# Softmax-denominator reciprocal buffers shared by both heads of a pair, with new reuse waits in the attention stage

A Trainium2 kernel in raw Bass, reviewed for correctness before it was run.

## The reference

~~~python
import jax, jax.numpy as jnp
from jax import lax
import numpy as np
D_MODEL = 1024
BATCH = 1
SEQ = 2048
DEPTH = 1
DEC_BATCH = 1
DEC_SEQ = 64
PAST_LEN = 128
CHUNK = 64
MIX_WIDTH = D_MODEL
ATTN_WIDTH = MIX_WIDTH // 2
POOL_WIDTH = MIX_WIDTH - ATTN_WIDTH
HEAD_DIM = 64
N_HEADS = ATTN_WIDTH // HEAD_DIM
POOL_WINDOWS = (2, 4, 8, 16)
N_POOL_GROUPS = len(POOL_WINDOWS)
POOL_GROUP = POOL_WIDTH // N_POOL_GROUPS
POOL_HIST = max(POOL_WINDOWS) - 1
Q_BLOCK = 128
EPS = 1e-6
IN_COLS = 4 * ATTN_WIDTH + N_HEADS + 2 * POOL_WIDTH
kernel_name = "fox_pool_hybrid_stream_step"
def rmsnorm(x, g):
    xf = x.astype(jnp.float32)
    y = xf * lax.rsqrt(jnp.mean(xf * xf, axis=-1, keepdims=True) + EPS)
    return (y * g.astype(jnp.float32)).astype(x.dtype)
def ada_terms(c, w_ada, b_ada):
    m = jax.nn.silu(c) @ w_ada + b_ada
    shift, scale, gate = jnp.split(m, 3, axis=-1)
    return shift, scale, gate
def project(x, c, norm_g, w_ada, b_ada, w_in, b_f):
    shift, scale, gate = ada_terms(c, w_ada, b_ada)
    h = rmsnorm(x, norm_g) * (1.0 + scale[:, None, :]) + shift[:, None, :]
    p = h @ w_in
    B, L, _ = p.shape
    A = ATTN_WIDTH
    q = p[..., 0:A].reshape(B, L, N_HEADS, HEAD_DIM)
    k = p[..., A:2 * A].reshape(B, L, N_HEADS, HEAD_DIM)
    v = p[..., 2 * A:3 * A].reshape(B, L, N_HEADS, HEAD_DIM)
    ag = p[..., 3 * A:4 * A]
    o = 4 * A
    logf = jax.nn.log_sigmoid(p[..., o:o + N_HEADS].astype(jnp.float32) + b_f.astype(jnp.float32))
    o += N_HEADS
    u = p[..., o:o + POOL_WIDTH]
    pg = p[..., o + POOL_WIDTH:o + 2 * POOL_WIDTH]
    return q, k, v, ag, logf, u, pg, gate
def fox_prompt(q, k, v, logf):
    B, L, H, dh = q.shape
    nb = L // Q_BLOCK
    Ft = jnp.cumsum(logf, axis=1).transpose(0, 2, 1)
    qb = q.reshape(B, nb, Q_BLOCK, H, dh).transpose(1, 0, 2, 3, 4)
    Fb = Ft.reshape(B, H, nb, Q_BLOCK).transpose(2, 0, 1, 3)
    kpos = jnp.arange(L)
    sc = 1.0 / np.sqrt(dh).astype(np.float32)
    def blk(args):
        qi, Fi, i = args
        qpos = i * Q_BLOCK + jnp.arange(Q_BLOCK)
        s = jnp.einsum('bqhd,bkhd->bhqk', qi, k, preferred_element_type=jnp.float32) * sc
        s = s + (Fi[:, :, :, None] - Ft[:, :, None, :])
        s = jnp.where(kpos[None, :] <= qpos[:, None], s, -jnp.inf)
        pr = jax.nn.softmax(s, axis=-1)
        return jnp.einsum('bhqk,bkhd->bqhd', pr.astype(v.dtype), v)
    out = lax.map(blk, (qb, Fb, jnp.arange(nb)))
    return out.transpose(1, 0, 2, 3, 4).reshape(B, L, H * dh)
def fox_sample(q, k_new, v_new, logf_new, cache_k, cache_v, cache_logf):
    B, L, H, dh = q.shape
    P = cache_k.shape[1]
    k = jnp.concatenate([cache_k.astype(k_new.dtype), k_new], axis=1)
    v = jnp.concatenate([cache_v.astype(v_new.dtype), v_new], axis=1)
    lf = jnp.concatenate([cache_logf.astype(jnp.float32), logf_new], axis=1)
    Ft = jnp.cumsum(lf, axis=1).transpose(0, 2, 1)
    sc = 1.0 / np.sqrt(dh).astype(np.float32)
    s = jnp.einsum('bqhd,bkhd->bhqk', q, k, preferred_element_type=jnp.float32) * sc
    s = s + (Ft[:, :, P:, None] - Ft[:, :, None, :])
    qpos = P + jnp.arange(L)
    kpos = jnp.arange(P + L)
    s = jnp.where(kpos[None, :] <= qpos[:, None], s, -jnp.inf)
    pr = jax.nn.softmax(s, axis=-1)
    return jnp.einsum('bhqk,bkhd->bqhd', pr.astype(v.dtype), v).reshape(B, L, H * dh)
def pool_mix(u_ext, start_pos, w_pool, pool_scale):
    B, E, C = u_ext.shape
    L = E - POOL_HIST
    uf = u_ext.astype(jnp.float32)
    cs = jnp.concatenate([jnp.zeros((B, 1, C), jnp.float32), jnp.cumsum(uf, axis=1)], axis=1)
    hi = cs[:, POOL_HIST + 1:POOL_HIST + 1 + L]
    pos = start_pos + jnp.arange(L)
    means = []
    for g, w in enumerate(POOL_WINDOWS):
        sl = slice(g * POOL_GROUP, (g + 1) * POOL_GROUP)
        lo = cs[:, POOL_HIST + 1 - w:POOL_HIST + 1 - w + L, sl]
        cnt = jnp.minimum(pos + 1, w).astype(jnp.float32)[None, :, None]
        means.append((hi[..., sl] - lo) / cnt)
    d = (jnp.concatenate(means, axis=-1) - uf[:, POOL_HIST:]).astype(u_ext.dtype)
    d = d.reshape(B, L, N_POOL_GROUPS, POOL_GROUP)
    y = jnp.einsum('blgc,gcd->blgd', d, w_pool).reshape(B, L, C)
    return y * pool_scale
def merge(x, attn, ag, pool, pg, gate, w_out):
    z = jnp.concatenate([attn * jax.nn.silu(ag), pool * jax.nn.silu(pg)], axis=-1)
    return x + gate[:, None, :] * (z @ w_out)
def setup_inputs(seed: int = 0) -> dict:
    key = jax.random.key(seed)
    ks = jax.random.split(key, 20)
    f32 = jnp.float32
    D = D_MODEL
    nrm = lambda k, s: jax.random.normal(k, s, f32)
    return {
        "x_prompt": nrm(ks[0], (BATCH, SEQ, D)),
        "x_sample": nrm(ks[1], (DEC_BATCH, DEC_SEQ, D)),
        "c_prompt": nrm(ks[2], (BATCH, D)),
        "c_sample": nrm(ks[3], (DEC_BATCH, D)),
        "cache_k": nrm(ks[4], (DEPTH, DEC_BATCH, PAST_LEN, N_HEADS, HEAD_DIM)),
        "cache_v": nrm(ks[5], (DEPTH, DEC_BATCH, PAST_LEN, N_HEADS, HEAD_DIM)),
        "cache_logf": jax.nn.log_sigmoid(nrm(ks[6], (DEPTH, DEC_BATCH, PAST_LEN, N_HEADS)) + 2.0),
        "state_pool": nrm(ks[7], (DEPTH, DEC_BATCH, POOL_HIST, POOL_WIDTH)),
        "norm_g": 1.0 + 0.05 * nrm(ks[8], (DEPTH, D)),
        "w_ada": 0.3 * D ** -0.5 * nrm(ks[9], (DEPTH, D, 3 * D)),
        "b_ada": 0.02 * nrm(ks[10], (DEPTH, 3 * D)),
        "w_in": D ** -0.5 * nrm(ks[11], (DEPTH, D, IN_COLS)),
        "b_f": 0.1 * nrm(ks[12], (DEPTH, N_HEADS)),
        "w_pool": POOL_GROUP ** -0.5 * nrm(ks[13], (DEPTH, N_POOL_GROUPS, POOL_GROUP, POOL_GROUP)),
        "pool_scale": 1.0 + 0.1 * nrm(ks[14], (DEPTH, POOL_WIDTH)),
        "w_out": MIX_WIDTH ** -0.5 * nrm(ks[15], (DEPTH, MIX_WIDTH, D)),
        "final_g": 1.0 + 0.05 * nrm(ks[16], (D,)),
    }
def reference(x_prompt, x_sample, c_prompt, c_sample, cache_k, cache_v, cache_logf, state_pool,
              norm_g, w_ada, b_ada, w_in, b_f, w_pool, pool_scale, w_out, final_g):
    xp, xs = x_prompt, x_sample
    past = cache_k.shape[2]
    kp_l, vp_l, fp_l, pp_l, ks_l, vs_l, fs_l, ps_l = [], [], [], [], [], [], [], []
    for l in range(DEPTH):
        q, k, v, ag, logf, u, pg, gate = project(xp, c_prompt, norm_g[l], w_ada[l], b_ada[l], w_in[l], b_f[l])
        attn = fox_prompt(q, k, v, logf)
        u_ext = jnp.pad(u, ((0, 0), (POOL_HIST, 0), (0, 0)))
        pool = pool_mix(u_ext, 0, w_pool[l], pool_scale[l])
        xp = merge(xp, attn, ag, pool, pg, gate, w_out[l])
        kp_l.append(k); vp_l.append(v); fp_l.append(logf); pp_l.append(u_ext[:, -POOL_HIST:])
        q, k, v, ag, logf, u, pg, gate = project(xs, c_sample, norm_g[l], w_ada[l], b_ada[l], w_in[l], b_f[l])
        attn = fox_sample(q, k, v, logf, cache_k[l], cache_v[l], cache_logf[l])
        u_ext = jnp.concatenate([state_pool[l].astype(u.dtype), u], axis=1)
        pool = pool_mix(u_ext, past, w_pool[l], pool_scale[l])
        xs = merge(xs, attn, ag, pool, pg, gate, w_out[l])
        ks_l.append(k); vs_l.append(v); fs_l.append(logf); ps_l.append(u_ext[:, -POOL_HIST:])
    y_prompt = rmsnorm(xp, final_g)
    y_sample = rmsnorm(xs, final_g)
    k_prompt = jnp.stack(kp_l); v_prompt = jnp.stack(vp_l)
    logf_prompt = jnp.stack(fp_l); pool_prompt = jnp.stack(pp_l)
    k_sample = jnp.stack(ks_l); v_sample = jnp.stack(vs_l)
    logf_sample = jnp.stack(fs_l); pool_sample = jnp.stack(ps_l)
    return (y_prompt, y_sample, k_prompt, v_prompt, logf_prompt, pool_prompt,
            k_sample, v_sample, logf_sample, pool_sample)
_drawn_inputs = setup_inputs
def setup_inputs(seed=0):
    import zlib
    import numpy as np
    out = dict(_drawn_inputs(seed))
    spreads = {}
    factors = {'cache_k': 8.0, 'cache_v': 8.0, 'cache_logf': 8.0, 'state_pool': 8.0, 'pool_scale': 7.873}
    for name, (base, spread) in spreads.items():
        noise = np.random.default_rng([zlib.crc32(name.encode()), seed]).standard_normal(out[name].shape)
        drawn = base * np.exp(spread * noise) if base else spread * noise
        out[name] = __import__('jax').numpy.asarray(drawn.astype(out[name].dtype))
    for name, factor in factors.items():
        out[name] = (out[name] * factor).astype(out[name].dtype)
    return out
~~~

## The kernel before

This version passed the check below.

Parts that the change does not touch are left out, as marked.

~~~python
from contextlib import ExitStack
import concourse.bass as bass
from concourse import mybir
F32 = mybir.dt.float32
F32R = mybir.dt.float32r
BF16 = mybir.dt.bfloat16
ALU = mybir.AluOpType
ACT = mybir.ActivationFunctionType
AX = mybir.AxisListType.X
P = 128
D = 1024
KT = D // P
SEQ = 2048
DEC = 64
PAST = 128
HEADS = 8
DH = 64
PAIRS = HEADS // 2
GROUPS = 4
WINDOWS = (2, 4, 8, 16)
HIST = 15
A = 512
T = SEQ + DEC
TC = T + PAST
NQ = SEQ // P
EPS = 1e-6
SCALE = 1.0 / 8.0
MASKED = -1e30
CHUNKS = [(0, 512), (512, 512), (1024, 512), (1536, 288), (1824, 288)]
NCH = len(CHUNKS)
COL_Q, COL_K, COL_V, COL_AG, COL_F = 0, A, 2 * A, 3 * A, 4 * A
COL_U = COL_F + HEADS
COL_PG = COL_U + A
ROW_CP, ROW_CS, ROW_G, ROW_B, ROW_PS, NROWS = 0, 8, 16, 24, 48, 52
class Scope(ExitStack):
# ... lines 36 to 38 left out
    def sb(self, name, shape, dt=F32):
        return self.enter_context(self.nc.sbuf_tensor(f"{self.tag}_{name}", shape, dt))
    def ps(self, name, shape, dt=F32):
        return self.enter_context(self.nc.psum_tensor(f"{self.tag}_{name}", shape, dt))
    def sem(self, name):
        return self.enter_context(self.nc.semaphore(f"{self.tag}_{name}"))
# ... lines 45 to 59 left out
TILE_ORDER = ([("K", 0), ("Q", 0)] + [(kind, g) for g in range(GROUPS) for kind in ("U", "PG")]
              + [(kind, g) for g in range(1, PAIRS) for kind in ("Q", "K")] + [("AG", g) for g in range(PAIRS)])
TILES = [Tile(n, kind, g) for n, (kind, g) in enumerate(TILE_ORDER)]
TILE_CHUNKS = [Chunk(NCH * t.n + c, t, c) for t in TILES for c in range(NCH)]
NT = NQ + 1
PARTS = [(p * 512, 512) for p in range(4)] + [(SEQ, DEC)]
NP = len(PARTS)
U_DEC = HIST + SEQ
U_ALL = U_DEC + HIST + DEC
VC = A + HEADS
ACC_RING, M_RING, F_RING, ROW_RING, HL_RING, D_RING = 5, 3, 2, 2, 2, 2
# ... lines 71 to 97 left out
PROJECT_EVENTS = project_events()
# ... lines 99 to 103 left out
M_USES = uses(lambda kind, x: kind in ("cache", "state", "f_sum", "f_turn", "k_rows", "mix", "tails"), M_RING)
F_EV = {}
# ... lines 106 to 111 left out
F_USES = {key: Use(j, F_RING) for key, j in F_EV.items()}
HL_EV = {}
# ... lines 114 to 120 left out
HL_USES = {key: Use(j, HL_RING) for key, j in HL_EV.items()}
ROW_EV = {}
# ... lines 123 to 125 left out
ROW_USES = {key: Use(j, ROW_RING) for key, j in ROW_EV.items()}
SPLIT_CHUNKS = [ch.i for ch in TILE_CHUNKS if ch.tile.split]
PLAIN_CHUNKS = [ch.i for ch in TILE_CHUNKS if not ch.tile.split]
K_CHUNKS = [ch.i for ch in TILE_CHUNKS if ch.tile.kind == "K"]
FETCH_AT, QK_PARTS = NCH * 17, 10
FIRST_PAIR = ["cache"] + [ch.i for ch in TILE_CHUNKS if ch.tile.split and ch.tile.g == 0]
def load_qk(sp, dram, bufs, h, landed, which=range(QK_PARTS)):
# ... lines 133 to 141 left out
    for n in which:
        dst, src = parts[n]
        sp.dma_start(raw(dst), src).then_inc(landed, 16)
def stage_project(nc, io, keep, dram):
    ODD = [1.0 / n for n in (15, 13, 11, 9, 7, 5, 3)]
    NM = NT * HEADS
    HALF = A // 2
    V_HALF = ((0, HALF + HEADS), (HALF + HEADS, VC))
    GATE_AT = 3
    with Scope(nc, "prj") as s:
# ... lines 152 to 218 left out
        QUAD = [slice(32 * n, 32 * n + 2) for n in range(4)]
# ... lines 220 to 225 left out
        GATE_SLOT = (GATE_AT + 2) % 2
        ITEMS = NT + 1
# ... lines 228 to 305 left out
        def _(sp):
# ... lines 307 to 340 left out
            for kind, x in PROJECT_EVENTS:
# ... lines 342 to 365 left out
                elif kind == "f_turn":
                    sp.wait_ge(f_ok, 1)
                    sp.dma_start(io["logf_prompt"][0, 0].rearrange("(t p) h -> p t h", p=P), lf[:, 0:NQ, :]).then_inc(f_out, 16)
                    sp.dma_start(io["logf_sample"][0, 0], lf[0:DEC, NQ, :]).then_inc(f_out, 16)
                    sp.wait_ge(f_part, 5)
                    m_wait(sp, m_free, ("f_turn", 0), 1)
                    hi, (lo, nhi, nlo) = raw(fhi[:, :, :]), (fr[:, i, :, :] for i in range(3))
                    for r, (q, k) in enumerate(((hi, None), (None, nhi), (lo, None), (None, nlo))):
                        for name, x in (("fq", q), ("fk", k)):
                            src = one[:, :] if x is None else x[:, 0, :]
                            sp.dma_start(dram[f"{name}p"][r].rearrange("h (t p) -> (h t) p", p=P), src).then_inc(f_out, 16)
                            src = one[0:HEADS, 0:DEC] if x is None else x[0:HEADS, 1, 0:DEC]
                            sp.dma_start(dram[f"{name}d"][r, :, 0:DEC], src).then_inc(f_out, 16)
                        src = one[0:HEADS, :] if k is None else k[HEADS:2 * HEADS, 1, :]
                        sp.dma_start(dram["fkd"][r, :, DEC:DEC + PAST], src).then_inc(f_out, 16)
                elif kind == "k_rows":
                    use = ROW_USES["k_rows", x.i]
# ... lines 383 to 392 left out
                elif kind == "tails":
                    use = ROW_USES["tails", x]
                    m_wait(sp, m_free, ("tails", x), 1)
                    dst = io["pool_prompt"][0, 0] if x == 0 else io["pool_sample"][0, 0]
                    sp.dma_start(dst, row[use.slot][0:HIST, :]).then_inc(row_out[use.slot], 16)
            store_chunk(sp, TILE_CHUNKS[-1])
            sp.wait_ge(g_out, 64)
# ... lines 400 to 403 left out
        @block.gpsimd
        def _(pool):
            pool.memset(ident[:, :], 0.0).then_inc(const, 1)
            pool.memset(keep["mask"][:, :], 0.0).then_inc(const, 1)
            pool.memset(one[:, :], 1.0).then_inc(const, 1)
            pool.wait_ge(const, 3)
            pool.affine_select(out=ident[:, :], in_=ident[:, :], compare_op=ALU.not_equal, fill=1.0, base=0,
                               pattern=[[-1, P]], channel_multiplier=1).then_inc(const, 1)
            pool.affine_select(out=keep["mask"][:, :], in_=keep["mask"][:, :], compare_op=ALU.is_ge, fill=MASKED,
                               base=0, pattern=[[-1, P]], channel_multiplier=1).then_inc(const, 1)
            pool.affine_select(out=tri[:, :], in_=one[:, :], compare_op=ALU.is_ge, fill=0.0,
                               base=0, pattern=[[1, P]], channel_multiplier=-1).then_inc(const, 1)
            pool.wait_ge(const, 6)
            pool.tensor_copy(keep["identb"][:, :], ident[:, :]).then_inc(const, 1)
            pool.memset(fx[:, :, :], 0.0).then_inc(fill, 1)
            for g, w in enumerate(WINDOWS):
                for t in range(HIST + 1):
                    pool.memset(early[:, g, t:t + 1], w / min(t + 1, w)).then_inc(early_ok, 1)
            for t in range(NT):
                n = rows_of(t)
                pool.wait_ge(hi_ok, t + 1)
                pool.tensor_tensor(hlo[:, :, t * P:t * P + n], hf[:, t % 2, :].rearrange("p (k c) -> p k c", k=KT)[:, :, 0:n],
                                   raw(hhi[:, :, t * P:t * P + n]), ALU.subtract).then_inc(lo_ok, 1)
            for t in TILES:
                pool.wait_ge(wt_hi, t.n + 1)
                pool.tensor_tensor(wlo[t.n % 2][:, :, :], wraw[:, :, :], raw(whi[t.n % 2][:, :, :]),
                                   ALU.subtract).then_inc(wt_lo, 1)
        @block.tensor
        def _(pe):
# ... lines 433 to 492 left out
            for kind, x in PROJECT_EVENTS:
# ... lines 494 to 527 left out
                elif kind == "f_sum":
                    pe.wait_ge(f_ok, 2)
                    NF = NQ * HEADS
# ... lines 531 to 703 left out
        def _(dve):
            def stats(t):
# ... lines 706 to 709 left out
                dve.wait_ge(var, 2 * t + 1)
                dve.reciprocal(r[2], r[1]).then_inc(var, 1)
                dve.wait_ge(rs, t + 1)
                dve.tensor_scalar(r[4], r[3], r[3], r[1], ALU.mult, ALU.mult).then_inc(nr, 1)
# ... lines 714 to 739 left out
            def pool_part(g, p):
# ... lines 741 to 756 left out
                while n < win_n:
                    dst = bufs[0]
                    step(dve.tensor_tensor(dst[:, 2 * n - 1:end], src[:, 2 * n - 1:end], src[:, n - 1:end - n], ALU.add))
                    src, n, bufs = dst, 2 * n, bufs[::-1]
                if p == 0:
                    step(dve.tensor_tensor(src[:, HIST:HIST + win_n - 1], src[:, HIST:HIST + win_n - 1],
# ... lines 763 to 787 left out
            wide = [P, KT, 2]
            for n, (dst, bias) in enumerate(((keep["scale"], one_b[:, :]), (keep["shift"], cols[:, ROW_B:ROW_B + KT]))):
                for q in range(2):
                    ks = slice(4 * q, 4 * q + 4)
                    dve.tensor_tensor(dst[:, ks, :], ada[2 - 2 * n + q][:, 0:KT].rearrange("p (k w) -> p k w", w=2),
                                      bias[:, ks].unsqueeze(2).broadcast_to([P, 4, 2]), ALU.add).then_inc(ab, 1)
            dve.wait_ge(ab, 5)
# ... lines 795 to 831 left out
            step(dve.tensor_scalar(q, e, 2.0, None, ALU.add))
            step(dve.reciprocal(ax, q))
            step(dve.tensor_tensor(e, e, ax, ALU.mult))
            step(dve.tensor_tensor(sq_, e, e, ALU.mult))
# ... lines 836 to 844 left out
            for kind, x in PROJECT_EVENTS:
# ... lines 846 to 872 left out
                elif kind == "k_rows":
# ... lines 874 to 882 left out
                    last.then_inc(m_free, 1)
                elif kind == "pool":
                    if x == (0, 0):
                        dve.wait_ge(wp_in, 16)
# ... lines 887 to 917 left out
class Step:
    def __init__(self, index, head, groups):
        self.index, self.head, self.groups = index, head, groups
        self.rows = slice(4 * groups[0], 4 * groups[-1] + 4)
        self.pair, self.e = divmod(head, 2)
        self.blocks, self.pieces, self.units, self.outs = [], [], [], []
class Block:
# ... lines 925 to 940 left out
NR = NQ + 1
PIECE = 1024
STEP_GROUPS = ((0, 1), (2,), (3,))
NG = len(STEP_GROUPS)
STEPS = [Step(NG * h + n, h, groups) for h in range(HEADS) for n, groups in enumerate(STEP_GROUPS)]
BLOCKS, PIECES, UNITS, OUTS = [], [], [], []
# ... lines 947 to 955 left out
def plan(st):
    for c in st.groups:
# ... lines 958 to 964 left out
        if c == 0:
            put(BLOCKS, st.blocks, Block(st, NQ, DEC, SEQ, 0, SEQ, DEC + PAST, 0, 0, True))
            put(PIECES, st.pieces, Piece(st, c, NQ, DEC, 0, 0, DEC + PAST))
    for c in st.groups:
        out = put(OUTS, st.outs, Out(st, 512 * c, 512))
        for kt in key_tiles(c):
            put(UNITS, st.units, Unit(st, out, c, kt, kt * P, P, 512 * c, 512, max(0, kt - 4 * c) * P))
        if c == 0:
            out = put(OUTS, st.outs, Out(st, SEQ, DEC))
            put(UNITS, st.units, Unit(st, out, c, NQ + 1, DEC, PAST, SEQ, DEC, 0))
            put(UNITS, st.units, Unit(st, out, c, NQ, 0, DEC, SEQ, DEC, 0))
    for n, u in enumerate(st.units):
        u.first = n == 0 or st.units[n - 1].out is not u.out
# ... lines 978 to 985 left out
W_OUT = [Slice(k) for k in range(KT)]
S_RING, T_RING, W_RING, O_RING = 3, 3, 6, 2
LAST_PIECE = {u.i: max(p.i for p in u.step.pieces if p.c == u.c and (p.row == NQ) == u.dec and p.w0 <= u.w0) for u in UNITS}
ROW_END = {(b.step.index, b.row): b.i for b in BLOCKS if b.last}
NEVER = 1 << 40
class Plan:
    PRIORITY = {"PE": ("turn", "score", "value"), "ACT": ("out", "high", "exp", "w_high"), "DVE": ("low", "add", "score", "den", "w_low")}
    def __init__(self):
# ... lines 994 to 996 left out
        self.short = False
        self.tables = {"turn": UNITS, "value": UNITS, "high": UNITS, "low": UNITS, "out": OUTS, "add": OUTS, "exp": PIECES, "den": STEPS,
                       "w_high": W_OUT, "w_low": W_OUT}
    def at(self, what, i):
        return self.end.get((what, i), NEVER) if i >= 0 else 0
    def arrived(self, x, c):
        return 3000 + 700 * c if x.step.head == 0 else 0
    def ready(self, engine, kind, x):
        at = self.at
        if kind == "turn":
            return max(at("exp", LAST_PIECE[x.i]), at("low", x.i - T_RING))
        if kind == "value":
            return max(at("low", x.i), at("add", x.out.i - O_RING) if x.first else 0, self.arrived(x, x.c))
        if kind == "score" and engine == "PE":
            return at("copied", x.i - S_RING)
        if kind == "score":
            return max(at("score", x.i), at("turn", STEPS[x.step.index - 2].units[-1].i) if x.step.index >= 2 else 0)
        if kind == "high":
            return max(at("turn", x.i), at("value", x.i - W_RING))
        if kind == "exp":
            return at("copied", ROW_END[x.step.index, x.row])
        if kind == "out":
            return max(at("value", x.last_unit.i), at("add", x.i - O_RING))
        if kind == "low":
            return at("high", x.i)
        if kind == "add":
            return at("out", x.i)
        if kind == "w_high":
            return at("score", BLOCKS[-1].i)
        if kind == "w_low":
            return at("w_high", x.i)
        return at("exp", x.pieces[-1].i)
    def cost(self, engine, kind, x):
        if kind == "turn":
# ... lines 1031 to 1038 left out
        if kind in ("w_high", "w_low"):
            return (930 if kind == "w_high" else 1130), 150
        if kind == "den":
            return 300, 130
        return (165 if kind == "score" and x.last else 65) + 207 * (x.width if kind == "add" else x.n) // 200, 130
    def run(self):
        tables = {(e, k): self.tables.get(k, BLOCKS) for e, kinds in self.PRIORITY.items() for k in kinds}
        todo = sum(len(t) for t in tables.values())
        for _ in range(todo):
# ... lines 1048 to 1060 left out
            name = "copied" if (engine, kind) == ("DVE", "score") else kind
            self.end[name, x.index if kind == "den" else x.i] = begin + cost + latency
            self.next[engine, kind] = self.next.get((engine, kind), 0) + 1
            self.order[engine].append((kind, x))
        return self.order
ORDER = Plan().run()
def stage_finish(nc, io, keep, dram):
    KQ = DH + 4
    NB, NU, NO = len(BLOCKS), len(UNITS), len(OUTS)
    with Scope(nc, "att") as s:
# ... lines 1071 to 1073 left out
        qk = [keep["qk"], (s.sb("qa1", [P, T], F32R), s.sb("qb1", [KQ, T], F32R),
                           s.sb("ka1", [P, TC], F32R), s.sb("kb1", [KQ, TC], F32R))]
        qa, qb, ka, kb = ([x[n] for x in qk] for n in range(4))
        with Scope(nc, "gat") as a:
            gate = a.sb("gate", [P, 2, D])
            st_ = a.sb("st", [P, 6, NT])
        vt = [s.sb(f"vt{e}", [P, NQ + 2, P], F32R) for e in range(2)]
        SIZES = (4 * 512 + 4 * 1024 + DEC + PAST, 4 * 1536, 4 * SEQ)
        ARENA = SIZES[0] + SIZES[2]
        with Scope(nc, "zin") as a:
            zh = [a.sb(f"zh{n}", [P, KT, P], F32R) for n in range(2)]
            zl = [a.sb(f"zl{n}", [P, KT, P], F32R) for n in range(2)]
            xr = a.sb("xr", [P, 2, D])
            a.sb("gap", [P, ARENA - SIZES[2] - 6 * D])
            y = a.sb("y", [P, 2, D])
            o = a.sb("o", [P, 2, D])
            fg = a.sb("fg", [P, D])
            junk = a.sb("junk", [P, D], BF16)
        wts = s.sb("wts", [P, ARENA])
        whi = [s.sb(f"whi{n}", [P, 512], F32R) for n in range(W_RING)]
        wlo = [s.sb(f"wlo{n}", [P, 512], F32R) for n in range(W_RING)]
        top = s.sb("top", [P, 2, NR, 4])
        nm = s.sb("nm", [P, 2, NR])
        den = s.sb("den", [P, 2, NR, 2])
        rec = s.sb("rec", [P, 2, NG, 32])
        rec_t = s.sb("rec_t", [P, 2, NG, 32])
        tmp = s.sb("tmp", [P, 2, 512])
        att = s.sb("att", [P, T])
        rb = [s.sb(f"rb{n}", [P, 512]) for n in range(2)]
        ag = [s.sb(f"ag{n}", [P, 512]) for n in range(2)]
        zhi = [s.sb(f"zhi{n}", [P, 512], F32R) for n in range(2)]
        zlo = [s.sb(f"zlo{n}", [P, 512], F32R) for n in range(2)]
        sps = [s.ps(f"sps{n}", [P, 512]) for n in range(S_RING)]
        tps = [s.ps(f"tps{n}", [P, 512]) for n in range(T_RING)]
        ops = [s.ps(f"ops{n}", [P, 512]) for n in range(O_RING)]
        qk_in = [s.sem(f"qk_in{e}") for e in range(2)]
        v_in = [s.sem(f"v_in{e}") for e in range(2)]
        names = ("s_full", "s_free", "row_ok", "exp_ok", "t_full", "hi_ok", "lo_ok", "val_ok", "low_out", "out_ok",
                 "den_sum", "rec_zero", "rec_ok", "rect_ok", "g_mul", "g_hi", "g_z", "g_lo")
        (s_full, s_free, row_ok, exp_ok, t_full, hi_ok, lo_ok, val_ok, low_out, out_ok,
         den_sum, rec_zero, rec_ok, rect_ok, g_mul, g_hi, g_z, g_lo) = (s.sem(n) for n in names)
        rd_out, rb_in, z_out = ([s.sem(f"{n}{e}") for e in range(2)] for n in ("rd_out", "rb_in", "z_out"))
        QK, V = 16 * 10, 16 * 3
        NS, NRD = 5, 4 * NG
        v0_in = [s.sem(f"v0_in{c}") for c in range(4)]
        names = ("w_in", "w_hi", "w_lo", "p_in", "fg_in", "full0", "full1", "yg", "yr", "sq", "var", "rs", "nr", "o_ok",
                 "d_low", "yd", "var0", "o_half", "o_half2", "y_last")
        w_in, w_hi, w_lo, p_in, fg_in, full0, full1, yg, yr, sq, var, rs, nr, o_ok, \
            d_low, yd, var0, o_half, o_half2, y_last = (s.sem(f"f_{n}") for n in names)
        z_in = [s.sem(f"z_in{n}") for n in range(2)]
# ... lines 1124 to 1127 left out
        W = [P] * NQ + [DEC]
        TOKENS = [0, 1, NQ] + list(range(2, NQ))
        LAST_TILE = len(TOKENS) - 1
        wv = io["w_out"][0].rearrange("(k p) n -> p k n", p=P)
        LAST = NS * (PAIRS - 1)
        FIRST_UNITS = [next(u.i for u in UNITS if u.c == c) for c in range(4)]
# ... lines 1134 to 1136 left out
        def weights(st, row, w0, n):
            at = {0: 512 * row, 1: 4 * 512 + (row % 4) * 1024, 2: (row % 4) * 1536, 3: (row % 4) * 2048, 4: 4 * 512 + 4 * 1024}[row // 4]
            at += ARENA - SIZES[st.index % NG] if st.index % 2 else 0
            return wts[0:DEC if row == NQ else P, at + w0:at + w0 + n]
        def rows_done(st):
            return sum(sum(b.last for b in x.blocks) for x in STEPS[:st.index + 1])
        def gates(out):
            return NS * out.step.pair + out.i % NS
        def load_v(sp, h):
            e = h % 2
            v = dram["v"][:, :, bass.ts(h, P)]
            sp.dma_start(raw(vt[e][0:DEC, :, :]), v[:, 0:DEC].rearrange("t p c -> p t c")).then_inc(v_in[e], 16)
            for a, b in ((0, NQ), (NQ + 1, NQ + 2)):
                sp.dma_start(raw(vt[e][DEC:P, a:b, :]), v[a:b, DEC:P].rearrange("t p c -> p t c")).then_inc(v_in[e], 16)
        def load_first_v(eng, c):
            v = dram["v"][:, :, 0:P]
            eng.dma_start(raw(vt[0][:, 4 * c:4 * c + 4, :]), v[4 * c:4 * c + 4].rearrange("t p c -> p t c")).then_inc(v0_in[c], 16)
            if c == 0:
                eng.dma_start(raw(vt[0][0:DEC, NQ, :]), v[NQ, 0:DEC]).then_inc(v0_in[c], 16)
                eng.dma_start(raw(vt[0][:, NQ + 1, :]), v[NQ + 1]).then_inc(v0_in[c], 16)
        def rec_at(col):
            return 8 * P if col == SEQ else col + P * (col >= 8 * P)
        def rec_out(sp, st):
            sp.wait_ge(rect_ok, st.index + 1)
            h, e, r, first = st.head, st.e, st.rows, 0 in st.groups
            at = rec_at(P * r.start)
            for b in range(4):
                n = r.stop - r.start + (first and b < 2)
                dst = dram["rden"][h, at:at + P * n].rearrange("(t b c) -> b t c", b=4, c=32)[b]
                sp.dma_start(dst, rec_t[32 * b:32 * b + n, e, st.index % NG, :]).then_inc(rd_out[e], 16)
        def gate_in(sp, st):
            sp.wait_ge(rd_out[0], 16 * NRD * (st.pair + 1))
            sp.wait_ge(rd_out[1], 64 * (NG * st.pair + st.index % NG + 1))
            for out in st.outs:
                n = gates(out)
                if n >= 2:
                    sp.wait_ge(g_lo, n - 1)
                sp.dma_start(ag[n % 2][:, 0:out.width], dram["ag"][st.pair, :, out.cols]).then_inc(rb_in[n % 2], 16)
                for e in range(2):
                    sp.dma_start(rb[n % 2][halves(e)[0], 0:out.width],
                                 dram["rden"][2 * st.pair + e, rec_at(out.q0):rec_at(out.q0) + out.width].partition_broadcast(DH)).then_inc(rb_in[n % 2], 16)
                if n >= 1:
                    gate_out(sp, n - 1)
        def gate_out(sp, n):
            out = [x for x in OUTS if x.step.e == 1][n]
            sp.wait_ge(g_lo, n + 1)
            for part, z in enumerate((zhi, zlo)):
                sp.dma_start(dram["z"][part, out.step.pair, :, out.cols], raw(z[n % 2][:, 0:out.width])).then_inc(z_out[n % 2], 16)
        def z_gate(t):
            order = [out.q0 for out in OUTS if out.step.pair == PAIRS - 1 and out.step.e == 1]
            return LAST + order.index(SEQ if t == NQ else 512 * (t // 4))
        def load_token(sp, i):
            t = TOKENS[i]
            b, n, c0, g = i % 2, W[t], t * P, z_gate(t)
            if i >= 2:
                sp.wait_ge(full1, i - 1)
            sp.wait_ge(z_out[g % 2], 32 * (g // 2 + 1))
            low = zl[b][:, :, 0:n] if t < NQ else zh[b][:, :, DEC:2 * DEC]
            for part, z in enumerate((zh[b][:, :, 0:n], low)):
                sp.dma_start(raw(z), dram["z"][part, :, :, c0:c0 + n].rearrange("k p c -> p k c")).then_inc(z_in[b], 16)
# ... lines 1197 to 1200 left out
        def _(sp):
# ... lines 1202 to 1208 left out
            for st in STEPS:
# ... lines 1210 to 1213 left out
                rec_out(sp, st)
                at = st.index % NG
                if at == NG - 1 and st.head + 2 < HEADS:
                    sp.wait_ge(s_full, st.blocks[-1].i + 1)
                    load_qk(sp, dram, qk[st.e], st.head + 2, qk_in[st.e])
                elif at == NG - 1 and st.head + 2 == HEADS:
                    sp.wait_ge(s_full, st.blocks[-1].i + 1)
                    for n in range(2):
                        k = slice(n * KT // 2, (n + 1) * KT // 2)
                        sp.dma_start(o_raw[:, k, :], wv[:, k, :]).then_inc(w_in, 16)
                elif at == 0 and st.head >= 1:
                    sp.wait_ge(val_ok, STEPS[st.index - 1].units[-1].i + 1)
                    if st.head < HEADS - 1:
                        load_v(sp, st.head + 1)
                    else:
                        for which in range(2):
# ... lines 1230 to 1244 left out
        def _(pe):
            for kind, x in ORDER["PE"]:
                st = x.step
                h, e = st.head, st.e
                if kind == "score":
                    if x is BLOCKS[0]:
                        pe.wait_ge(keep["qk0_in"], QK)
                    elif h >= 1 and x is STEPS[NG * h].blocks[0]:
                        pe.wait_ge(qk_in[e], QK * (h // 2 + e))
                    if x.i >= S_RING:
# ... lines 1255 to 1263 left out
                elif kind == "turn":
# ... lines 1265 to 1269 left out
                    if x.dec:
                        mm = pe.transpose(bank[0:x.keys, 0:DEC], weights(st, NQ, x.w0, x.keys), keep["ident"][0:DEC, 0:DEC])
                    else:
                        for t in range(x.skip // P, 4):
# ... lines 1274 to 1276 left out
                elif kind == "value":
                    if h == 0 and x.i in FIRST_UNITS:
                        c = FIRST_UNITS.index(x.i)
                        pe.wait_ge(v0_in[c], 16 * (3 if c == 0 else 1))
                    elif h >= 1 and x is STEPS[NG * h].units[0]:
                        pe.wait_ge(v_in[e], V * (h // 2 + e))
                    if x.first and x.out.i >= O_RING:
# ... lines 1284 to 1316 left out
        def _(act):
            for kind, x in ORDER["ACT"]:
# ... lines 1319 to 1325 left out
                if kind == "exp":
                    act.wait_ge(row_ok, rows_done(st) - sum(b.last for b in st.blocks) + 1
                                + [b.row for b in st.blocks if b.last].index(x.row))
                    if x.i == st.pieces[0].i and st.index >= 2 * NG:
                        act.wait_ge(rec_ok, st.index - 2 * NG + 1)
                    w = weights(st, x.row, x.w0, x.n)
                    act.activation(w, w, ACT.Exp, bias=nm[0:x.m, e, x.row:x.row + 1],
                                   accum_out=den[0:x.m, e, x.row, x.part:x.part + 1]).then_inc(exp_ok, 1)
                elif kind == "high":
                    act.wait_ge(t_full, x.i + 1)
# ... lines 1336 to 1346 left out
            for i, t in enumerate(TOKENS):
                b, n = i % 2, W[t]
                if t == NQ:
                    for m in range(2):
                        act.wait_ge(full_h[m], i + 1)
                        act.activation(tmp[0:n, m, :], acc[b][m][DEC:2 * DEC, :], ACT.Copy).then_inc(d_low, 1)
                if i < LAST_TILE:
                    act.wait_ge(yr, 2 * (i + 1))
# ... lines 1355 to 1365 left out
                if i < LAST_TILE:
                    act.wait_ge(o_ok, i + 1)
                    dst = io["y_prompt"][0, t * P:t * P + n, :] if t < NQ else io["y_sample"][0]
                    act.dma_start(dst, o[0:n, b, :]).then_inc(y_out[b], 16)
                else:
                    act.wait_ge(nr, 3 * i + 3)
# ... lines 1372 to 1379 left out
        def _(dve):
            for kind, x in ORDER["DVE"]:
                if kind == "w_low":
                    dve.wait_ge(w_hi, x.i + 1)
                    dve.tensor_tensor(o_lo[:, x.i, :], o_raw[:, x.i, :], raw(o_hi[:, x.i, :]), ALU.subtract).then_inc(w_lo, 1)
                    continue
                st = x.step if kind != "den" else x
                e = st.e
                if kind == "score":
                    dve.wait_ge(s_full, x.i + 1)
                    if x is st.blocks[0] and st.index >= 2:
                        dve.wait_ge(t_full, STEPS[st.index - 2].units[-1].i + 1)
                    dve.tensor_scalar(weights(st, x.row, x.w0, x.n), sps[x.i % S_RING][0:x.m, 0:x.n],
                                      1.0, None, ALU.mult, ALU.max,
                                      accum_out=top[0:x.m, e, x.row, x.b:x.b + 1]).then_inc(s_free, 1)
                    if x.last:
                        dve.wait_ge(s_free, x.i + 1)
                        dve.tensor_reduce(nm[0:x.m, e, x.row:x.row + 1], top[0:x.m, e, x.row, 0:x.b + 1], AX, ALU.max,
                                          negate=True).then_inc(row_ok, 1)
                elif kind == "low":
                    b = x.i % W_RING
                    dve.wait_ge(hi_ok, x.i + 1)
                    dve.tensor_tensor(wlo[b][0:x.keys, x.skip:x.width], tps[x.i % T_RING][0:x.keys, x.skip:x.width],
                                      raw(whi[b][0:x.keys, x.skip:x.width]), ALU.subtract).then_inc(lo_ok, 1)
                elif kind == "add":
                    b = x.i % O_RING
                    main, _ = halves(e)
                    dve.wait_ge(low_out, x.i + 1)
                    if st.pair >= 1:
                        dve.wait_ge(g_lo, gates(x) - NS + 1)
                    dve.tensor_tensor(att[main, x.cols], ops[b][main, 0:x.width], tmp[main, b, 0:x.width],
                                      ALU.add).then_inc(out_ok, 1)
                elif kind == "den":
                    r = x.rows
                    dve.wait_ge(exp_ok, x.pieces[-1].i + 1)
                    if x.index % NG == 0 and x.head >= 2:
                        dve.wait_ge(rd_out[e], 16 * NRD * (x.head // 2))
                    if x.index % NG >= 1:
                        dve.tensor_tensor(den[:, e, r, 0], den[:, e, r, 0], den[:, e, r, 1], ALU.add).then_inc(den_sum, 1)
                        dve.wait_ge(den_sum, 2 * x.head + x.index % NG)
                    at, n = x.index % NG, r.stop - r.start
                    if x.index == 0:
                        dve.wait_ge(rec_zero, 1)
                    if at == 0:
                        dve.reciprocal(rec[0:DEC, e, at, n:n + 1], den[0:DEC, e, NQ:NR, 0])
                    dve.reciprocal(rec[:, e, at, 0:n], den[:, e, r, 0]).then_inc(rec_ok, 1)
                    dve.wait_ge(rec_ok, x.index + 1)
                    dve.transpose(rec_t[:, e, at, :], rec[:, e, at, :]).then_inc(rect_ok, 1)
            dve.wait_ge(p_in, 32)
            for i, t in enumerate(TOKENS):
                b, n = i % 2, W[t]
                which = 0 if t < NQ else 1
                r = [st_[0:n, j, i:i + 1] for j in range(6)]
                def residual(m):
                    cols = slice(m * 512, (m + 1) * 512)
                    dve.wait_ge(x_in[b], 16 * (i // 2 + 1))
                    dve.wait_ge(yg, 2 * i + m + 1)
                    if t == NQ:
                        dve.wait_ge(yd, m + 1)
                    dve.tensor_tensor(y[0:n, b, cols], y[0:n, b, cols], xr[0:n, b, cols], ALU.add).then_inc(yr, 1)
                for m in range(2):
                    cols = slice(m * 512, (m + 1) * 512)
                    dve.wait_ge(full_h[m], i + 1)
                    if t < NQ:
                        dve.tensor_tensor(y[0:n, b, cols], acc[b][m][0:n, :], gate[0:n, which, cols], ALU.mult).then_inc(yg, 1)
                    else:
                        dve.wait_ge(d_low, m + 1)
                        dve.tensor_tensor(y[0:n, b, cols], acc[b][m][0:n, :], tmp[0:n, m, :], ALU.add).then_inc(yg, 1)
                        dve.wait_ge(yg, 2 * i + m + 1)
                        dve.tensor_tensor(y[0:n, b, cols], y[0:n, b, cols], gate[0:n, which, cols], ALU.mult).then_inc(yd, 1)
                    if i == LAST_TILE:
                        residual(m)
# ... lines 1452 to 1462 left out
                    residual(0)
                    residual(1)
                    dve.wait_ge(sq, i + 1)
                    dve.tensor_scalar(r[1], r[0], 1.0 / D, EPS, ALU.mult, ALU.add).then_inc(var, 1)
                dve.wait_ge(var, 2 * i + 1)
                dve.reciprocal(r[2], r[1]).then_inc(var, 1)
                dve.wait_ge(rs, i + 1)
                dve.tensor_scalar(r[4], r[3], r[3], r[1], ALU.mult, ALU.mult).then_inc(nr, 1)
                dve.wait_ge(nr, 3 * i + 1)
                dve.tensor_scalar(r[5], r[4], -0.5, 1.5, ALU.mult, ALU.add).then_inc(nr, 1)
                dve.wait_ge(nr, 3 * i + 2)
                dve.tensor_scalar(r[4], r[5], r[3], None, ALU.mult).then_inc(nr, 1)
                dve.wait_ge(nr, 3 * i + 3)
                if i == 0:
                    dve.wait_ge(fg_in, 16)
                if i < LAST_TILE:
                    if i >= 2:
                        dve.wait_ge(y_out[b], 16 * (i // 2))
                    dve.scalar_tensor_tensor(out=o[0:n, b, :], in0=y[0:n, b, :], scalar=r[4], in1=fg[0:n, :],
                                             op0=ALU.mult, op1=ALU.mult).then_inc(o_ok, 1)
                else:
                    dve.tensor_scalar(o[0:n, b, 0:512], o[0:n, b, 0:512], r[4], None, ALU.mult).then_inc(o_half, 1)
        @block.gpsimd
        def _(pool):
            pool.memset(rec[:, :, :, :], 0.0).then_inc(rec_zero, 1)
            for out in OUTS:
                if out.step.e == 0:
                    continue
                pair, cols = out.step.pair, out.cols
                n = gates(out)
                hi, lo = zhi[n % 2][:, 0:out.width], zlo[n % 2][:, 0:out.width]
                a, r = ag[n % 2][:, 0:out.width], rb[n % 2][:, 0:out.width]
                pool.wait_ge(rb_in[n % 2], 48 * (n // 2 + 1))
                pool.tensor_tensor(a, a, r, ALU.mult).then_inc(g_mul, 1)
                pool.wait_ge(out_ok, out.i + 1)
                pool.wait_ge(g_mul, n + 1)
                if n >= 2:
                    pool.wait_ge(z_out[n % 2], 32 * (n // 2))
                pool.tensor_tensor(hi, a, att[:, cols], ALU.mult).then_inc(g_hi, 1)
                pool.tensor_tensor(r, a, att[:, cols], ALU.mult).then_inc(g_z, 1)
                pool.wait_ge(g_hi, n + 1)
                pool.wait_ge(g_z, n + 1)
                pool.tensor_tensor(lo, r, raw(hi), ALU.subtract).then_inc(g_lo, 1)
_IN = ["x_prompt", "x_sample", "c_prompt", "c_sample", "cache_k", "cache_v", "cache_logf", "state_pool",
       "norm_g", "w_ada", "b_ada", "w_in", "b_f", "w_pool", "pool_scale", "w_out", "final_g"]
_OUT = [("y_prompt", (1, SEQ, D)), ("y_sample", (1, DEC, D)),
        ("k_prompt", (1, 1, SEQ, HEADS, DH)), ("v_prompt", (1, 1, SEQ, HEADS, DH)), ("logf_prompt", (1, 1, SEQ, HEADS)),
        ("pool_prompt", (1, 1, HIST, A)),
        ("k_sample", (1, 1, DEC, HEADS, DH)), ("v_sample", (1, 1, DEC, HEADS, DH)), ("logf_sample", (1, 1, DEC, HEADS)),
        ("pool_sample", (1, 1, HIST, A))]
_SCRATCH = {"v": [NQ + 2, P, HEADS * P], "k": [PAIRS, 2, P, TC], "q": [PAIRS, 2, P, T], "ag": [PAIRS, P, T],
            "fqp": [4, HEADS, SEQ], "fqd": [4, HEADS, DEC], "fkp": [4, HEADS, SEQ], "fkd": [4, HEADS, DEC + PAST],
            "gate": [2, D], "z": [2, KT, P, T], "rden": [HEADS, T + DEC]}
def build(nc, io):
    dram = {n: nc.dram_tensor(f"scratch_{n}", s, F32, kind="Internal").ap() for n, s in _SCRATCH.items()}
    with Scope(nc, "keep") as s:
# ... lines 1519 to 1548 left out
        KQ = DH + 4
# ... lines 1550 to 1558 left out
def kernel(**inputs):
# ... lines 1560 to 1564 left out
    for name in _IN:
        a = np.ascontiguousarray(inputs[name])
        arrays[f"in_{name}"] = a
        io[name] = nc.dram_tensor(f"in_{name}", a.shape, mybir.dt.from_np(a.dtype), kind="ExternalInput").ap()
    for name, shape in _OUT:
        io[name] = nc.dram_tensor(f"out_{name}", shape, F32, kind="ExternalOutput").ap()
# ... lines 1571 to 1574 left out
~~~

## The change

The change halves `rec` and `rec_t` by dropping their head-parity axis, so each holds one 32-column slot per step group instead of one per group and parity. Each slot is now reused by the next head rather than the head after that. The old once-per-head wait on `rd_out[e]` gives way to two waits per step. One is on `rect_ok`, for the transpose that last read the `rec` slot; the other is on `rd_out[1 - e]`, for the DMAs that last read the `rec_t` slot.

~~~diff
--- before.py
+++ after.py
@@ -1094,10 +1094,10 @@
         wlo = [s.sb(f"wlo{n}", [P, 512], F32R) for n in range(W_RING)]
         top = s.sb("top", [P, 2, NR, 4])
         nm = s.sb("nm", [P, 2, NR])
         den = s.sb("den", [P, 2, NR, 2])
-        rec = s.sb("rec", [P, 2, NG, 32])
-        rec_t = s.sb("rec_t", [P, 2, NG, 32])
+        rec = s.sb("rec", [P, NG, 32])
+        rec_t = s.sb("rec_t", [P, NG, 32])
         tmp = s.sb("tmp", [P, 2, 512])
         att = s.sb("att", [P, T])
         rb = [s.sb(f"rb{n}", [P, 512]) for n in range(2)]
         ag = [s.sb(f"ag{n}", [P, 512]) for n in range(2)]
@@ -1162,9 +1162,9 @@
             at = rec_at(P * r.start)
             for b in range(4):
                 n = r.stop - r.start + (first and b < 2)
                 dst = dram["rden"][h, at:at + P * n].rearrange("(t b c) -> b t c", b=4, c=32)[b]
-                sp.dma_start(dst, rec_t[32 * b:32 * b + n, e, st.index % NG, :]).then_inc(rd_out[e], 16)
+                sp.dma_start(dst, rec_t[32 * b:32 * b + n, st.index % NG, :]).then_inc(rd_out[e], 16)
         def gate_in(sp, st):
             sp.wait_ge(rd_out[0], 16 * NRD * (st.pair + 1))
             sp.wait_ge(rd_out[1], 64 * (NG * st.pair + st.index % NG + 1))
             for out in st.outs:
@@ -1411,21 +1411,22 @@
                                       ALU.add).then_inc(out_ok, 1)
                 elif kind == "den":
                     r = x.rows
                     dve.wait_ge(exp_ok, x.pieces[-1].i + 1)
-                    if x.index % NG == 0 and x.head >= 2:
-                        dve.wait_ge(rd_out[e], 16 * NRD * (x.head // 2))
                     if x.index % NG >= 1:
                         dve.tensor_tensor(den[:, e, r, 0], den[:, e, r, 0], den[:, e, r, 1], ALU.add).then_inc(den_sum, 1)
                         dve.wait_ge(den_sum, 2 * x.head + x.index % NG)
                     at, n = x.index % NG, r.stop - r.start
                     if x.index == 0:
                         dve.wait_ge(rec_zero, 1)
+                    elif x.index >= NG:
+                        dve.wait_ge(rect_ok, x.index - NG + 1)
+                        dve.wait_ge(rd_out[1 - e], 64 * (NG * ((x.head - 1) // 2) + at + 1))
                     if at == 0:
-                        dve.reciprocal(rec[0:DEC, e, at, n:n + 1], den[0:DEC, e, NQ:NR, 0])
-                    dve.reciprocal(rec[:, e, at, 0:n], den[:, e, r, 0]).then_inc(rec_ok, 1)
+                        dve.reciprocal(rec[0:DEC, at, n:n + 1], den[0:DEC, e, NQ:NR, 0])
+                    dve.reciprocal(rec[:, at, 0:n], den[:, e, r, 0]).then_inc(rec_ok, 1)
                     dve.wait_ge(rec_ok, x.index + 1)
-                    dve.transpose(rec_t[:, e, at, :], rec[:, e, at, :]).then_inc(rect_ok, 1)
+                    dve.transpose(rec_t[:, at, :], rec[:, at, :]).then_inc(rect_ok, 1)
             dve.wait_ge(p_in, 32)
             for i, t in enumerate(TOKENS):
                 b, n = i % 2, W[t]
                 which = 0 if t < NQ else 1
@@ -1483,9 +1484,9 @@
                 else:
                     dve.tensor_scalar(o[0:n, b, 0:512], o[0:n, b, 0:512], r[4], None, ALU.mult).then_inc(o_half, 1)
         @block.gpsimd
         def _(pool):
-            pool.memset(rec[:, :, :, :], 0.0).then_inc(rec_zero, 1)
+            pool.memset(rec[:, :, :], 0.0).then_inc(rec_zero, 1)
             for out in OUTS:
                 if out.step.e == 0:
                     continue
                 pair, cols = out.step.pair, out.cols
~~~

## The check

The check is the build for the chip, then a run in the instruction-level simulator with its race detector on. The run must end, and the outputs must be finite and agree with the reference within bounds. The ways it can end:

A. it passes
B. a data race: two accesses to the same memory (SBUF, PSUM or DRAM) that nothing orders, a PSUM bank conflict among them
C. a semaphore race: a wait that different increments can meet, or an increment or clear that is not ordered with a wait and can change what the wait sees
D. deadlock or hang: instructions wait on each other for ever, whether the build finds the cycle, the simulator stops, or the run times out
E. NaN or inf turns up in an output or on the way
F. wrong values: finite, but they differ from the reference by more than the check allows
G. a read of memory that was never written or still holds another tile's data, or an access out of bounds
H. the build refuses the kernel: no space, an operand or instruction that the hardware rules do not allow, or a check of the builder such as low-precision accumulation
I. the chip stops the program with an error

## The review, before the run

**Slot reuse.** Step `NG*h + at` now takes slot `at`, last used by step `NG*(h-1) + at`, whose head has parity `1 - e`. NG is 3.

**`rec` (DVE writes, DVE transpose reads).** `dve.wait_ge(rect_ok, x.index - NG + 1)` covers this. `rect_ok` rises once per step, only from DVE transposes in step order, so the value names exactly the needed transpose. Safe. `rec_zero` is awaited at index 0, and later steps follow it on the same queue. Each slot keeps its shape from head to head (8 columns plus the decode column in slot 0, then 4 and 4), so the transpose always reads initialised data.

**`rec_t` (DVE transpose writes, SP DMAs read).** The only protection is `dve.wait_ge(rd_out[1 - e], 64 * (NG * ((x.head - 1) // 2) + at + 1))`. The arithmetic is right if completions arrive in order: each step issues four DMAs of +16, which is 64. Head 1 waits for 64, 128, 192 on `rd_out[0]`; head 2 waits for the same on `rd_out[1]`; head 3 waits for 256, 320, 384 on `rd_out[0]`. The question is whether a partial count identifies particular DMAs.

- **Even heads, waiting on `rd_out[1]`.** `gate_in` contains `sp.wait_ge(rd_out[1], 64 * (NG * st.pair + st.index % NG + 1))`. The value matches a call right after `rec_out` of the same odd-head step. SP then does not issue the next step's four DMAs until the current four have landed. The count is exact.

- **Odd heads, waiting on `rd_out[0]`.** Nothing similar is visible for even heads. `rec_out` waits only for `rect_ok`. The visible SP code between steps waits on `val_ok` or `s_full`, never on `rd_out[0]`. The full-head wait in `gate_in` comes only during the odd head, after its own `rec_out`.

Take step 3 (head 1, `at = 0`). DVE has already queued the transposes of steps 0, 1 and 2, so SP may have issued all twelve DMAs, worth 192. The wait asks for 64. Three of step 0's DMAs plus one of step 1's also give 64, and so do partial engine increments from many of them. One of step 0's DMAs may still be reading `rec_t[:, 0, :]` when step 3's transpose overwrites it. Step 4, waiting for 128, has the same ambiguity; step 5, waiting for 192, is exact. Heads 3, 5 and 7 repeat the pattern.

The Trainium skill's DMA page says completion is not FIFO per issuing engine, and that DMAs in flight on one semaphore can fill each other's count. No other edge closes the gap. The `g_lo` waits in `add` concern earlier pairs, and each `gate_in` of the current pair follows only its own den step.

The old code avoided this. `16 * NRD * (x.head // 2)` was the full total of all earlier heads of that parity, with no later increment possible before the wait. The surrounding rings (`z_out`, `rb_in`, `v0_in`) also use totals or separate semaphores. In simulated time a step is far longer than a small DMA, so values would probably be right; the fault is one of ordering.

**Deadlock.** `den(index)` needs SP to reach `rec_out(index - 3)`, which may sit behind `gate_in(index - 4)` and its `g_lo` waits. Those need adds of step `index - 4` or earlier. Scores of `index` follow the turns of `index - 2`. With T_RING 3, W_RING 6 and O_RING 2, those turns force the adds of `index - 4` earlier in DVE order. No cycle found.

**Other checks.**
- `gate_in`'s totals on `rd_out[0]` are unchanged and exact, because the next even head's DMAs are issued later.
- `den` reuse still rests on `rec_ok`, which is untouched.
- All `rec` and `rec_t` slices, including the Pool memset, match the 3-D shapes. The buffers shrink, so space is not at risk.
- The arithmetic is the same, so no new NaN source appears.

The least trusted place is the partial-count wait on `rd_out[1 - e]` for odd heads. A detector should report the ambiguous wait itself; it might instead report the `rec_t` overwrite as a data race.

Chances: A 16%, B 13%, C 64%, D 3%, E 1%, F 1%, G 1%, H 1%, I 0%.

Forecast: C

## The result

The version failed with a semaphore race.

~~~text
SemaphoreRace: DVE (I-13745) waits for semaphore $202 att_rd_out0 >= 64, which can be met by SP (I-6498) (incremented it to 16), SP (I-6499) (incremented it to 32), SP (I-6500) (incremented it to 48), SP (I-6501) (incremented it to 64) and also by SP (I-6508) (incremented it to 144), SP (I-6509) (incremented it to 160), SP (I-6510) (incremented it to 176), SP (I-6511) (incremented it to 192): on hardware the wait may pass after either.
~~~

## The repair

A later version passed the same check. Against the failing version:

~~~diff
--- before.py
+++ after.py
@@ -1106,21 +1106,22 @@
         sps = [s.ps(f"sps{n}", [P, 512]) for n in range(S_RING)]
         tps = [s.ps(f"tps{n}", [P, 512]) for n in range(T_RING)]
         ops = [s.ps(f"ops{n}", [P, 512]) for n in range(O_RING)]
         qk_in = [s.sem(f"qk_in{e}") for e in range(2)]
         v_in = [s.sem(f"v_in{e}") for e in range(2)]
         names = ("s_full", "s_free", "row_ok", "exp_ok", "t_full", "hi_ok", "lo_ok", "val_ok", "low_out", "out_ok",
                  "den_sum", "rec_zero", "rec_ok", "rect_ok", "g_mul", "g_hi", "g_z", "g_lo")
         (s_full, s_free, row_ok, exp_ok, t_full, hi_ok, lo_ok, val_ok, low_out, out_ok,
          den_sum, rec_zero, rec_ok, rect_ok, g_mul, g_hi, g_z, g_lo) = (s.sem(n) for n in names)
-        rd_out, rb_in, z_out = ([s.sem(f"{n}{e}") for e in range(2)] for n in ("rd_out", "rb_in", "z_out"))
+        rb_in, z_out = ([s.sem(f"{n}{e}") for e in range(2)] for n in ("rb_in", "z_out"))
+        rd_out = [s.sem(f"rd_out{n}") for n in range(NG)]
         QK, V = 16 * 10, 16 * 3
-        NS, NRD = 5, 4 * NG
+        NS = 5
         v0_in = [s.sem(f"v0_in{c}") for c in range(4)]
         names = ("w_in", "w_hi", "w_lo", "p_in", "fg_in", "full0", "full1", "yg", "yr", "sq", "var", "rs", "nr", "o_ok",
                  "d_low", "yd", "var0", "o_half", "o_half2", "y_last")
         w_in, w_hi, w_lo, p_in, fg_in, full0, full1, yg, yr, sq, var, rs, nr, o_ok, \
             d_low, yd, var0, o_half, o_half2, y_last = (s.sem(f"f_{n}") for n in names)
         z_in = [s.sem(f"z_in{n}") for n in range(2)]
         x_in = [s.sem(f"x_in{n}") for n in range(2)]
         y_out = [s.sem(f"y_out{n}") for n in range(2)]
         full_h = (full0, full1)
@@ -1157,22 +1158,21 @@
         def rec_at(col):
             return 8 * P if col == SEQ else col + P * (col >= 8 * P)
         def rec_out(sp, st):
             sp.wait_ge(rect_ok, st.index + 1)
             h, e, r, first = st.head, st.e, st.rows, 0 in st.groups
             at = rec_at(P * r.start)
             for b in range(4):
                 n = r.stop - r.start + (first and b < 2)
                 dst = dram["rden"][h, at:at + P * n].rearrange("(t b c) -> b t c", b=4, c=32)[b]
-                sp.dma_start(dst, rec_t[32 * b:32 * b + n, st.index % NG, :]).then_inc(rd_out[e], 16)
+                sp.dma_start(dst, rec_t[32 * b:32 * b + n, st.index % NG, :]).then_inc(rd_out[st.index % NG], 16)
         def gate_in(sp, st):
-            sp.wait_ge(rd_out[0], 16 * NRD * (st.pair + 1))
-            sp.wait_ge(rd_out[1], 64 * (NG * st.pair + st.index % NG + 1))
+            sp.wait_ge(rd_out[st.index % NG], 128 * (st.pair + 1))
             for out in st.outs:
                 n = gates(out)
                 if n >= 2:
                     sp.wait_ge(g_lo, n - 1)
                 sp.dma_start(ag[n % 2][:, 0:out.width], dram["ag"][st.pair, :, out.cols]).then_inc(rb_in[n % 2], 16)
                 for e in range(2):
                     sp.dma_start(rb[n % 2][halves(e)[0], 0:out.width],
                                  dram["rden"][2 * st.pair + e, rec_at(out.q0):rec_at(out.q0) + out.width].partition_broadcast(DH)).then_inc(rb_in[n % 2], 16)
                 if n >= 1:
@@ -1414,19 +1414,19 @@
                     dve.wait_ge(exp_ok, x.pieces[-1].i + 1)
                     if x.index % NG >= 1:
                         dve.tensor_tensor(den[:, e, r, 0], den[:, e, r, 0], den[:, e, r, 1], ALU.add).then_inc(den_sum, 1)
                         dve.wait_ge(den_sum, 2 * x.head + x.index % NG)
                     at, n = x.index % NG, r.stop - r.start
                     if x.index == 0:
                         dve.wait_ge(rec_zero, 1)
                     elif x.index >= NG:
                         dve.wait_ge(rect_ok, x.index - NG + 1)
-                        dve.wait_ge(rd_out[1 - e], 64 * (NG * ((x.head - 1) // 2) + at + 1))
+                        dve.wait_ge(rd_out[at], 64 * x.head)
                     if at == 0:
                         dve.reciprocal(rec[0:DEC, at, n:n + 1], den[0:DEC, e, NQ:NR, 0])
                     dve.reciprocal(rec[:, at, 0:n], den[:, e, r, 0]).then_inc(rec_ok, 1)
                     dve.wait_ge(rec_ok, x.index + 1)
                     dve.transpose(rec_t[:, at, :], rec[:, at, :]).then_inc(rect_ok, 1)
             dve.wait_ge(p_in, 32)
             for i, t in enumerate(TOKENS):
                 b, n = i % 2, W[t]
                 which = 0 if t < NQ else 1
~~~

## Which parts matter

Each of these was run through the same check:

- only the part of the repair at lines 1166 to 1169 (from `sp.dma_start(dst, rec_t[32 * b:32 * b + n, st.index % NG, :]).then_inc`) of the failing version: was refused by the build ("IndexError: list index out of range /   line 1558, in build: stage_finish(nc, io, keep, dram) /   line 1199, in stage_finish: @block.sync")
- only the part of the repair at lines 1423 to 1423 (from `dve.wait_ge(rd_out[1 - e], 64 * (NG * ((x.head - 1) // 2) + at + 1))`) of the failing version: was refused by the build ("IndexError: list index out of range /   line 1572, in kernel: build(nc, io) /   line 1559, in build: stage_finish(nc, io, keep, dram)")
- the repair without its part at lines 1115 to 1117 (from `rd_out, rb_in, z_out = ([s.sem(f"{n}{e}") for e in range(2)] for n in `) of the failing version: was refused by the build ("IndexError: list index out of range /   line 1558, in build: stage_finish(nc, io, keep, dram) /   line 1199, in stage_finish: @block.sync")
- the repair without its part at lines 1423 to 1423 (from `dve.wait_ge(rd_out[1 - e], 64 * (NG * ((x.head - 1) // 2) + at + 1))`) of the failing version: deadlocked ("DeadlockException: Deadlock detected! / simulate(): machine quiescent with 25 timeline(s) still parked — deadlock: /   core 0 I-12106: parked on SemWait { wait: SyncWait { sync_type: semaphore, id: 188, ant_name: Some("att_t_full"), wait_mode: sem_ge_imm, wait_value: Some(72), wait_reg: None }, receive_overhead_ns: 4 }")

## Why

**The fault.** The change made head `h`'s `rec_t` slot `at` reusable by head `h + 1`. It guarded the reuse with `dve.wait_ge(rd_out[1 - e], 64 * (NG * ((x.head - 1) // 2) + at + 1))`. The semaphore was still kept per head parity: `rec_out` ended in `.then_inc(rd_out[e], 16)`. All three steps of one head therefore add to one semaphore, four DMAs of 16 each, 192 per head.

**How the message arises.** With e = 1 and at = 0, the formula gives 64 on `rd_out[0]` only for head 1, which is step 3. The tool's `att_rd_out0 >= 64` is that wait. On this semaphore the first four increments (16 to 64) belong to step 0, the next four (80 to 128) to step 1, and the four listed as 144 to 192 to step 2.

DVE runs the transposes of steps 0, 1 and 2 before it reaches this wait. `rec_out` waits only for `rect_ok`, so SP may have issued all twelve DMAs by then. Any 64 counts out of the possible 192 pass the wait. It does not prove that step 0's four DMAs have finished reading slot 0 of `rec_t`, which step 3's transpose overwrites.

Step 4's wait for 128 is weak in the same way. Step 5's 192 is the full total of head 0 and is exact. The report names step 2's increments and not step 1's; nothing shown says why.

**The repair.** It makes one semaphore per slot:

- `rd_out = [s.sem(f"rd_out{n}") for n in range(NG)]` creates three.
- `rec_out` now increments `rd_out[st.index % NG]`.
- DVE waits `dve.wait_ge(rd_out[at], 64 * x.head)`. Heads 0 to `head - 1` have put exactly 64 each on that slot. The next increment needs this step's own transpose, which comes after the wait on DVE. The wait is for a full total, so no other increment can stand in.
- `gate_in` waits for `rd_out[st.index % NG]` at `128 * (st.pair + 1)`, which is the running total on that slot up to and including both heads of the pair. It reads only this step's columns of `rden`, which that slot's DMAs write.

This removes the ambiguity and does not merely quiet the checker: the count now names particular DMAs. Dropping `NRD` only removes a name no longer used. The new `rect_ok` wait and the smaller buffers were left as they were and are not at fault.

**What the part runs decide.** None of the four partial versions passed.

- The `rec_out`/`gate_in` part alone, the DVE wait alone, and the repair without the declaration part each index a third semaphore in a list of two, hence `IndexError`.
- The repair without the new DVE wait deadlocks. In DVE order, step 5's old wait asks for 192 on `rd_out[0]`. That semaphore now counts slot 0 only and stands at 128 after steps 0 and 3. The next 64 would come from step 6's DMAs. SP issues these after step 6's transpose, which stands later on DVE than step 5's wait. DVE waits for something behind itself. The printed message shows a parked wait on `att_t_full`, not this one, so the tool text does not itself name the chain.

**Not settled.** No run shows wrong values in the failing version, nor how often the overwrite would really meet a DMA in flight.

## On a chip

It could do harm: the Trainium skill's DMA page says completions are not FIFO per issuing engine and that in-flight DMAs sharing a semaphore can fill each other's count, with stale data seen on trn2 in one such program. Here step 3's transpose could overwrite `rec_t` under step 0's outgoing DMA and send wrong reciprocals to `rden`. This rests on that page and the code; no chip run is shown, and the timing may make it rare.

## The review in hindsight

The review named the fault and the letter. The deciding step was to ask "whether a partial count identifies particular DMAs" and then to treat the two parities apart. For `rd_out[1]`, the wait in `gate_in` matches the count step by step. For `rd_out[0]`, `rec_out` waits for `rect_ok` alone, so twelve DMAs worth 192 can be open when step 3 asks for 64. The tool reported exactly that wait.

Its illustration used "three of step 0's DMAs plus one of step 1's", while the tool listed step 2's increments. The increments of either step can help to make up the 64, so this is no flaw in the reasoning. Its remark that the old `16 * NRD * (x.head // 2)` was a full total is the principle the repair restores, with a separate semaphore per slot.

## What to carry to other kernels

When a buffer's reuse distance is shortened, check whether the semaphore guarding it is divided as finely as the slots are. A wait for part of a running total does not say which DMAs have landed when later ones may already be in flight on the same semaphore, unless the later ones are issued only after the counted ones have landed. Prefer one semaphore per slot and wait for the total of everything issued on it so far, and check that nothing more can be issued on it before that wait has passed. When semaphores are divided anew, change every increment and every wait together: here one old wait left behind turned the race into a deadlock.
